# A change to a kernel

A Trainium2 kernel in raw Bass. Each change is traced through the code before it is run; then its result is given, and at the end why.

## The inputs

From the reference program:

~~~python
D_MODEL = 1024
BATCH = 1
SEQ = 512
DEPTH = 2
N_A_LAYERS = DEPTH // 2
N_B_LAYERS = DEPTH - N_A_LAYERS
D_FF = 2816
RMS_EPS = 1e-6
RWKV_HEAD_DIM = 64
RWKV_HEADS = D_MODEL // RWKV_HEAD_DIM
D_DECAY_LORA = 64
D_AAA_LORA = 64
D_MV_LORA = 32
D_GATE_LORA = 64
GN_EPS = 64e-5
DIL_GROUPS = ((128, 1), (512, 4), (2048, 16))
N_GROUPS = len(DIL_GROUPS)
ATTN_HEAD_DIM = 64
ATTN_HEADS = D_MODEL // ATTN_HEAD_DIM
Q_WIDTH = N_GROUPS * ATTN_HEADS * ATTN_HEAD_DIM
NEG_INF = -1e30
kernel_name = "rwkv7_yoco_dilated_macaron"
_drawn_inputs = setup_inputs
def setup_inputs(seed: int = 0) -> dict:
    key = jax.random.key(seed)
    ks = iter(jax.random.split(key, 40))
    f32 = jnp.float32
    D, F, NA, NB = D_MODEL, D_FF, N_A_LAYERS, N_B_LAYERS
    H, N = RWKV_HEADS, RWKV_HEAD_DIM
    def nrm(shape, scale):
        return jax.random.normal(next(ks), shape, f32) * scale
    def gain(shape):
        return 1.0 + nrm(shape, 0.02)
    def unif(shape, lo, hi):
        return jax.random.uniform(next(ks), shape, f32, lo, hi)
    return {
        "x": nrm((BATCH, SEQ, D), 1.0),
        "ffn_norm": gain((DEPTH, 2, D)),
        "ffn_w_in": nrm((DEPTH, 2, D, 2 * F), D ** -0.5),
        "ffn_w_out": nrm((DEPTH, 2, F, D), F ** -0.5),
        "mix_norm": gain((DEPTH, D)),
        "rwkv_mu": unif((NA, 6, D), 0.0, 1.0),
        "rwkv_w_rkv": nrm((NA, 3, D, D), D ** -0.5),
        "rwkv_w0": unif((NA, D), -5.0, -1.0),
        "rwkv_w1": nrm((NA, D, D_DECAY_LORA), D ** -0.5),
        "rwkv_w2": nrm((NA, D_DECAY_LORA, D), 0.1 * D_DECAY_LORA ** -0.5),
        "rwkv_a0": nrm((NA, D), 0.1),
        "rwkv_a1": nrm((NA, D, D_AAA_LORA), D ** -0.5),
        "rwkv_a2": nrm((NA, D_AAA_LORA, D), 0.5 * D_AAA_LORA ** -0.5),
        "rwkv_v0": 1.0 + nrm((NA - 1, D), 0.1),
        "rwkv_v1": nrm((NA - 1, D, D_MV_LORA), D ** -0.5),
        "rwkv_v2": nrm((NA - 1, D_MV_LORA, D), 0.5 * D_MV_LORA ** -0.5),
        "rwkv_g1": nrm((NA, D, D_GATE_LORA), D ** -0.5),
        "rwkv_g2": nrm((NA, D_GATE_LORA, D), D_GATE_LORA ** -0.5),
        "rwkv_k_k": 0.85 + nrm((NA, D), 0.05),
        "rwkv_k_a": 1.0 + nrm((NA, D), 0.05),
        "rwkv_r_k": nrm((NA, H, N), 0.1),
        "rwkv_ln_w": gain((NA, D)),
        "rwkv_ln_b": nrm((NA, D), 0.02),
        "rwkv_w_o": nrm((NA, D, D), D ** -0.5),
        "kv_norm": gain((D,)),
        "w_kv": nrm((D, 2 * Q_WIDTH), D ** -0.5),
        "k_norm": gain((N_GROUPS, ATTN_HEAD_DIM)),
        "attn_w_q": nrm((NB, D, Q_WIDTH), D ** -0.5),
        "q_norm": gain((NB, N_GROUPS, ATTN_HEAD_DIM)),
        "attn_w_o": nrm((NB, ATTN_HEADS * ATTN_HEAD_DIM, D), (ATTN_HEADS * ATTN_HEAD_DIM) ** -0.5),
    }
def setup_inputs(seed=0):
    import zlib
    import numpy as np
    out = dict(_drawn_inputs(seed))
    spreads = {}
    factors = {'ffn_norm': 3.323,
     'mix_norm': 2.884,
     'rwkv_w1': 8.0,
     'rwkv_w2': 8.0,
     'rwkv_k_k': 3.06,
     'rwkv_ln_w': 5.329,
     'rwkv_ln_b': 5.223,
     'kv_norm': 8.0,
     'k_norm': 8.0,
     'q_norm': 8.0}
    for name, (base, spread) in spreads.items():
        noise = np.random.default_rng([zlib.crc32(name.encode()), seed]).standard_normal(out[name].shape)
        drawn = base * np.exp(spread * noise) if base else spread * noise
        out[name] = __import__('jax').numpy.asarray(drawn.astype(out[name].dtype))
    for name, factor in factors.items():
        out[name] = (out[name] * factor).astype(out[name].dtype)
    return out
~~~

## The kernel

This version passes the check below. Parts that the changes do not touch are left out, as marked.

~~~python
from contextlib import ExitStack
import numpy as np
import concourse.bass as bass
from concourse import mybir
F32 = mybir.dt.float32
F32R = mybir.dt.float32r
ALU = mybir.AluOpType
ACT = mybir.ActivationFunctionType
AX = mybir.AxisListType
BF16 = mybir.dt.bfloat16
NEG = -1e30
P = 128
# ... lines 13 to 17 left out
ORDER = """
# ... lines 19 to 25 left out
    bs-1.0 state+0.1 lift+0.5 kk+2.0 inv-1.3 zs-2.5 decay-2.5 pend+0.0 ylo-1.0 gp-2.0 decay-2.6 zs-2.6
# ... lines 27 to 29 left out
EARLY = ("zwza", "tw", "ta", "dec", "undec", "pscan", "uscan", "pend", "tk", "kkp", "kk", "kka", "kp", "ara", "arr",
# ... lines 31 to 33 left out
def rwkv_steps(pairs, chunks):
# ... lines 35 to 40 left out
    for i in range(-3, pairs + 3):
        for kind, ahead, n in order:
# ... lines 43 to 45 left out
            elif q == pairs and kind in SPLIT_AT:
# ... lines 47 to 49 left out
    last = max(steps.index(("s", pairs - 1, chunks - 1)), steps.index(("gp", pairs - 2, 0)),
               steps.index(("ytp", pairs - 2, 0)))
# ... lines 52 to 56 left out
def build(nc, a, out, lo=0, upto=99):
    x_in = a["x"]
    _, T, D = x_in.shape
    KT = D // P
    FF = a["ffn_w_out"].shape[2]
    FT = FF // P
    TB = T // P
    EPS = 1e-6
    GROUPS = FT // 2
    G_CHUNKS = KT // 2
    FFN_CHUNKS = GROUPS * G_CHUNKS + FT
    assert T == 512 and D == 1024 and FT % 2 == 0 and GROUPS % 2 == 1 and (FT - 2) % SLOTS == 0
    ctx = ExitStack()
    with ctx:
# ... lines 71 to 75 left out
        psum = ctx.enter_context(nc.psum_tensor("bank", [P, 8, 512], F32))
        bank = [psum[:, i, :] for i in range(8)]
        def tensors(stack, **shapes):
            return [stack.enter_context(nc.sbuf_tensor(n, [P, *sh], dt)) for n, (sh, dt) in shapes.items()]
        CH, HD = 64, 64
        NC, UNITS = T // CH, 2 * TB
        K_SQ_AT = 3 * KT * P + 32 + KT * (T + 1) + 12 * T
        C2_GAP = K_SQ_AT - 2 * NC * 2 * CH - (5 * T + 4 * NC * (CH + 1) + 5 * CH + 40 + 4 * NC + 2 * NC * CH + T
                                              + NC * CH + 2 * NC * 2 * CH + KT * CH)
        x, w_hi, ident, ones, par, stat, umask, lmask, ident2, head_ind = tensors(
            ctx, x=((KT, T), F32), w_hi=((SLOTS, CHUNK), F32R), ident=((P,), F32), ones=((P,), F32),
            par=((256,), F32), stat=((4, 16), F32), umask=((2, P), F32), lmask=((LEVELS, CH), F32), ident2=((CH,), F32),
            head_ind=((KT, 2 * KT), F32))
        (w_raw,) = tensors(ctx, w_raw=((SLOTS, CHUNK), F32))
        with ExitStack() as c:
            units_b, inv_g, _, bk, inv_x = tensors(
                c, units_b=((2, NC, 3 * CH), F32), inv_g=((T // 2,), F32), units_gap=((3 * T // 2,), F32),
                bk=((2, NC, 2, CH), F32), inv_x=((T,), F32))
        (w_lo,) = tensors(ctx, w_lo=((SLOTS, CHUNK), F32R))
        with ExitStack() as c:
            (hid_first,) = tensors(c, hid_first=((2, 2, T), F32R))
        square, ssq, diag, rstd = tensors(
            ctx, square=((2, T), F32), ssq=((T,), F32), diag=((TB, P), F32), rstd=((T,), F32))
        HT, KP = T // 2, KT // 2
        with ExitStack() as c:
            with ExitStack() as c1:
                xg_hi, xg_lo = tensors(c1, xg_hi=((KT, T), F32R), xg_lo=((KT, T), F32R))
            (hid,) = tensors(c, hid=((FT, T), F32))
            with ExitStack() as c1:
                xa, xs = tensors(c1, xa=((KP, 2, T), F32), xs=((3, KP, HT), F32))
            with ExitStack() as c1:
                (hid_hl,) = tensors(c1, hid_hl=((2, SLOTS, T), F32R))
            xa_lo, xs_lo, xa_hi, xs_hi = tensors(
                c, xa_lo=((KP, 2, T), F32R), xs_lo=((3, KP, HT), F32R), xa_hi=((KP, 2, T), F32R), xs_hi=((3, KP, HT), F32R))
            with ExitStack() as c1:
                (wt,) = tensors(c1, wt=((SLOTS, 3, 2, P), F32))
            wt_lo, wt_hi, gate, up, part = tensors(
                c, wt_lo=((SLOTS, 3, 2, P), F32R), wt_hi=((SLOTS, 3, 2, P), F32R), gate=((2, T), F32), up=((2, T), F32),
                part=((2, 2, HT), F32))
        with ExitStack() as c:
            x_rows, par_rows = tensors(c, x_rows=((TB, D), F32), par_rows=((2, P), F32))
        with ExitStack() as c:
            with ExitStack() as c1:
                lora_wa, lora_g, _, h, mixed, mix_hi, mix_lo, k_sq = tensors(
                    c1, lora_wa=((2, KT, P), F32), lora_g=((KT, P), F32), c1_gap=((32,), F32), h=((KT, T + 1), F32), mixed=((4, T), F32),
                    mix_hi=((4, T), F32R), mix_lo=((4, T), F32R), k_sq=((KT, T), F32))
            with ExitStack() as c2:
                (tw, ta, dec, undec, resets, pcum, yt, ysq, ys, state, decayed, zs, cst, bs, units_k, ktok, inv_u, ln_w, bv,
                 _, ar, sel, ucum, kk, tk, pend) = tensors(
                    c2, tw=((T,), F32), ta=((T,), F32), dec=((NC, CH + 1), F32), undec=((NC, CH + 1), F32),
                    resets=((NC, CH + 1), F32), pcum=((NC, CH + 1), F32), yt=((T,), F32), ysq=((T,), F32), ys=((T,), F32),
                    state=((2, CH), F32), decayed=((CH,), F32), zs=((2, CH), F32), cst=((5, 8), F32),
                    bs=((4, NC), F32), units_k=((2, NC, 2 * CH), F32), ktok=((2, NC, CH), F32), inv_u=((T,), F32),
                    ln_w=((KT, CH), F32), bv=((NC, CH), F32), c2_gap=((C2_GAP,), F32), ar=((3, NC, 2, CH), F32),
                    sel=((KT, P), F32), ucum=((NC, CH + 1), F32), kk=((T,), F32), tk=((T,), F32), pend=((3, NC), F32))
            tensors(c, both=((13352 + KT * T,), F32))
            with ExitStack() as c3:
                y_hi, y_lo = tensors(c3, y_hi=((KT, T), F32R), y_lo=((KT, T), F32R))
            k_all, r_all, v2, lora_u, lora2 = tensors(
                c, k_all=((KT, T), F32), r_all=((KT, T), F32), v2=((KT, NC, CH), F32), lora_u=((2, T), F32),
                lora2=((2, D), F32))
        NG = a["k_norm"].shape[0]
        HEADS = D // HD
        with ExitStack() as c:
            with ExitStack() as c1:
                tensors(c1, xg_place=((2 * KT, T), F32))
            with ExitStack() as c2:
                values, probs, probs_t = tensors(
                    c2, values=((2, NG, TB, P), F32), probs=((2, 2, 2, 2 * P), F32), probs_t=((2, 2, 4, P), F32))
            with ExitStack() as c3:
                (spread_w,) = tensors(c3, spread_w=((2, 2, TB, 2, HD), F32))
            _, q_all = tensors(c, xg_again=((2 * KT, T), F32), q_all=((KT, NG, T), F32))
            with ExitStack() as c4:
                stage, raw, raw_sq, group_stat = tensors(
                    c4, stage=((2, 4, T), F32), raw=((TB, T), F32), raw_sq=((2, T), F32), group_stat=((4, 8 * TB), F32))
            with ExitStack() as c5:
                (keys,) = tensors(c5, keys=((2, NG, T), F32))
            with ExitStack() as c6:
                (o_hl,) = tensors(c6, o_hl=((KT, 2, T), F32R))
            (_, masks_f, masks_bf, select, onehot, penalty, sums, picked, turned, joint) = tensors(
# ... lines 156 to 160 left out
        v_dram = nc.dram_tensor("v_dram", (NG, TB, P, D), F32, kind="Internal").ap()
# ... lines 162 to 170 left out
        for name in ("kv_norm", "rwkv_w0", "rwkv_a0", "rwkv_k_k", "rwkv_k_a", "rwkv_r_k", "rwkv_ln_w", "rwkv_ln_b"):
# ... lines 172 to 174 left out
            elif name != "kv_norm":
                v = v[0]
            vectors.append((name, v))
        for i, (name, _) in enumerate(vectors):
# ... lines 179 to 205 left out
        EVENTS = dict(
            exps=2, scan=4, kk=1, tk=1, kka=1, kp=1, ar=2, bk=2, pend=1, rk=1, bs=1,
# ... lines 208 to 210 left out
        S = {name: sem(f"rwkv_{name}") for name in EVENTS}
# ... lines 212 to 215 left out
        x_landed = [sem(f"x_landed{b}") for b in range(TB)]
        par_turned = sem("par_turned")
        par_ready = sem("par_ready")
        x_turned = sem("x_turned")
# ... lines 220 to 225 left out
        x_new = sem("x_new")
        sq_ready = sem("sq_ready")
        ssq_ready = sem("ssq_ready")
        xg_hi_ready = sem("xg_hi_ready")
# ... lines 230 to 275 left out
        def load_chunk(sp, c, halves, i=None, step=0):
# ... lines 277 to 294 left out
        def split_lo(pool, c, i=None, step=0):
            s = c % SLOTS
            pool.wait_ge(w_hi_ready, plus(c + 1, i, step))
            pool.tensor_tensor(w_lo[:, s, :], w_raw[:, s, :], w_hi[:, s, :].bitcast(F32),
                               ALU.subtract).then_inc(w_lo_ready, 1)
        def split_hi_run(act, c, n):
            if n >= 2 * SLOTS:
                with act.Fori(0, n // SLOTS) as i:
                    for u in range(SLOTS):
                        split_hi(act, c + u, i, SLOTS)
                c, n = c + n // SLOTS * SLOTS, n % SLOTS
            for u in range(n):
                split_hi(act, c + u)
        def split_lo_run(pool, c, n):
            if n >= 2 * SLOTS:
                with pool.Fori(0, n // SLOTS) as i:
                    for u in range(SLOTS):
                        split_lo(pool, c + u, i, SLOTS)
                c, n = c + n // SLOTS * SLOTS, n % SLOTS
            for u in range(n):
                split_lo(pool, c + u)
        def products(pe, o, s, w0, x_hi, x_lo, start, stop):
            hi, lo = w_hi[:, s, w0:w0 + P], w_lo[:, s, w0:w0 + P]
            pe.matmul(o, hi, x_hi, start=start, stop=False)
            pe.matmul(o, hi, x_lo, start=False, stop=False)
            return pe.matmul(o, lo, x_hi, start=False, stop=stop)
        def products_turned(pe, o, s, w0, x_hi, x_lo, start, stop):
            hi, lo = w_hi[:, s, w0:w0 + 512], w_lo[:, s, w0:w0 + 512]
            pe.matmul(o, x_hi, hi, start=start, stop=False)
            pe.matmul(o, x_lo, hi, start=False, stop=False)
            return pe.matmul(o, x_hi, lo, start=False, stop=stop)
        def place(ph, m):
            return ph["order"].index(m)
        def update_dve(dve, ph):
            u, p, st = ph["update"], ph["prep"], ph["stat"]
            def new_x(i):
# ... lines 331 to 337 stand in the diff
                elif ph["order"] == IN_ORDER:
                    dve.wait_ge(out_done, ph["outs"] + i + 1)
                elif i == 3:
                    dve.wait_ge(w_used, ph["c0"] - G_CHUNKS)
                else:
                    dve.wait_ge(out_done, ph["outs"] + i + 1 - i // 4)
                dve.scalar_tensor_tensor(x[:, m], bank[m][:, :], ph["scale"], x[:, m],
                                         ALU.mult, ALU.add).then_inc(x_new, 1)
            def low(i):
                m = ph["order"][i]
                dve.wait_ge(xg_hi_ready, KT * p + i + 1)
                dve.scalar_tensor_tensor(xg_lo[:, m], x[:, m], col(ph["gain"], m), xg_hi[:, m].bitcast(F32),
                                         ALU.mult, ALU.subtract).then_inc(xg_lo_ready, 1)
            def add_squares(i):
                dve.wait_ge(sq_ready, KT * st + i + 1)
                if i == 0:
                    dve.tensor_copy(ssq[:, :], square[:, 0]).then_inc(ssq_ready, 1)
# ... lines 355 to 360 stand in the diff
                    new_x(i)
                    if i > 0:
                        low(i - 1)
                        add_squares(i - 1)
                if first:
                    low(first - 1)
# ... lines 367 to 374 stand in the diff
                if u is not None and i + ahead < KT:
                    new_x(i + ahead)
                if ph["ssq"] is not None:
                    add_squares(i)
        def update_act(act, ph, first=0, end=KT):
            u, p, st = ph["x"], ph["prep"], ph["stat"]
            for i in range(first, end):
                m = ph["order"][i]
                act.wait_ge(x_new, KT * u + i + 1)
                if ph["update"] is None:
                    act.wait_ge(w_used, ph["c0"] - QKV_CHUNKS + m // 2 + 1)
                if p is not None:
                    act.activation(xg_hi[:, m], x[:, m], ACT.Copy, scale=col(ph["gain"], m)).then_inc(xg_hi_ready, 1)
                if st is not None:
                    if KT * ph["ssq"] + i >= 2:
                        act.wait_ge(ssq_ready, KT * ph["ssq"] + i - 1)
                    act.activation(square[:, i % 2], x[:, m], ACT.Square).then_inc(sq_ready, 1)
                if u == 0 and i % 2 == 1 and i < 2 * LEAD - 2:
                    split_hi(act, i // 2 + 1)
        def columns(ph):
            return TB if ph is mix0 else 2 * TB
        def mean_square_pe(pe, ph, b):
            if b == 0:
                pe.wait_ge(ssq_ready, KT * (ph["ssq"] + 1))
                pe.wait_ge(x_new, KT * (ph["x"] + 1))
            ts = slice(b * P, (b + 1) * P) if b < TB else slice(b - TB, T, TB)
            last = pe.matmul(bank[7][:, b:b + 1], ssq[:, ts], ones[:, 0:1], start=True, stop=True)
            if b == columns(ph) - 1:
                last.then_inc(ms_ready, 1)
        def spread_squares_pe(pe, ph):
            pe.wait_ge(ssq_ready, KT * (ph["ssq"] + 1))
            pe.wait_ge(x_new, KT * (ph["x"] + 1))
            if ph["cols"] is not None:
                pe.wait_ge(var_ready, ph["cols"] + 1)
            pe.matmul(bank[7][:, :], ones[:, :], ssq[:, :], start=True, stop=True).then_inc(squares_spread, 1)
        def rstd_dve(dve, ph):
# ... lines 411 to 414 left out
            dve.tensor_scalar(rstd[:, :], bank[7][:, :], 1.0 / D, EPS, ALU.mult, ALU.add).then_inc(rstd_step, 1)
# ... lines 416 to 425 left out
        def columns_dve(dve, ph):
            st = ph["cols"]
            n = columns(ph)
            dve.wait_ge(ms_ready, st + 1)
            dve.tensor_scalar(stat[:, 0, 0:n], bank[7][:, 0:n], 1.0 / D, EPS,
                              ALU.mult, ALU.add).then_inc(var_ready, 1)
            dve.wait_ge(var_ready, st + 1)
            dve.reciprocal(stat[:, 1, 0:n], stat[:, 0, 0:n]).then_inc(inv_ready, 1)
# ... lines 434 to 436 left out
            for b in range(TB):
                dve.tensor_scalar(diag[:, b], ident[:, :], stat[:, 2, b:b + 1], None,
                                  ALU.mult).then_inc(diag_ready, 1)
        def columns_act(act, ph):
            n = columns(ph)
            act.wait_ge(inv_ready, ph["cols"] + 1)
            act.activation(stat[:, 2, 0:n], stat[:, 1, 0:n], ACT.Sqrt).then_inc(root_ready, 1)
        IN_ORDER = tuple(range(KT))
        PLAIN = 3
        TILES = FT - 2 * PLAIN
# ... lines 447 to 451 left out
        first, second = slice(0, HT), slice(HT, T)
        def seven_bank(n, m):
            return bank[4 * ((n + PLAIN) % 2) + m][:, 0:HT]
        def hid_at(f):
            return f - AHEAD if f >= AHEAD else f + FT - AHEAD
        def seven_start(ph):
            return ph["c0"] + PLAIN * G_CHUNKS
        def out_start(ph):
            return seven_start(ph) + WT_CHUNKS
        def ffn_load(sp, ph):
# ... lines 462 to 464 left out
            def group(g, js=range(G_CHUNKS)):
                for j in js:
                    load_chunk(sp, c0 + g * G_CHUNKS + j, column_halves([
# ... lines 468 to 478 left out
            def seven_tile(n, i=None):
                at = (n + 2 * PLAIN) * P
                tile = slice(at, at + P) if i is None else bass.ds(plus(at, i, 2 * P), P)
# ... lines 482 to 497 left out
            for k in range(4 * SLOTS, FT):
                f = (k + AHEAD) % FT
# ... lines 500 to 503 left out
        def weight_sums(dve, ph, q, i=None):
# ... lines 505 to 517 left out
        def weight_sums_lo(dve, ph, q, i=None):
# ... lines 519 to 523 left out
        def weight_his(act, ph, q, i=None):
# ... lines 525 to 530 left out
        def normed_dve(dve, ph):
# ... lines 532 to 534 left out
            a11, a12, a21, a22 = xa[:, :, 0, first], xa[:, :, 1, first], xa[:, :, 0, second], xa[:, :, 1, second]
# ... lines 536 to 544 left out
        def normed_places(own, summed):
            return [own[:, :, 0, first], summed[:, 0], summed[:, 1], own[:, :, 1, first], own[:, :, 0, second],
# ... lines 547 to 562 left out
        def hid_high(act, ph, k, i=None):
            base, c1 = ph["nth"] * FT, out_start(ph)
            act.wait_ge(hid_done, base + min(k + AHEAD + 1, FT) if k < AHEAD else base + FT)
# ... lines 566 to 568 left out
        def hid_low(dve, ph, k, i=None):
            base = ph["nth"] * FT
            hi, low = hid_slot(k)
            dve.wait_ge(hid_hi_ready, plus(base + k + 1, i, SLOTS))
            dve.tensor_tensor(low, hid_source(k, i), hi.bitcast(F32), ALU.subtract).then_inc(hid_lo_ready, 1)
        def ffn_act(act, ph):
            c0, base = ph["c0"], ph["nth"] * FT
# ... lines 576 to 590 left out
            def frame(n, i=None):
# ... lines 592 to 607 left out
                act.activation(gate[:, n % 2, first], seven_bank(n, C11), ACT.Silu)
# ... lines 609 to 614 left out
            normed_his(act, ph, slice(0, 2))
# ... lines 616 to 618 left out
            normed_his(act, ph, slice(2, 4))
            split_hi(act, c0 + 2 * SLOTS + 2)
            normed_his(act, ph, slice(4, 7))
# ... lines 622 to 647 left out
            for j in range(AHEAD + 3 * SLOTS, FT + LEAD):
                if c1 + j < CHUNKS:
                    split_hi(act, c1 + j)
                if j < FT:
                    hid_high(act, ph, j)
        def ffn_dve(dve, ph):
            c0, base = ph["c0"], ph["nth"] * FT
# ... lines 655 to 659 left out
            def plain_scaled(g):
                dve.wait_ge(w_used, c0 + G_CHUNKS * (g + 1))
# ... lines 662 to 670 left out
            def ups(n, i=None):
# ... lines 672 to 674 left out
                dve.tensor_tensor(up[:, f, first], seven_bank(n, C12), part[:, f, 0], ALU.add)
# ... lines 676 to 702 left out
            normed_los(dve, ph, slice(A11, S2))
            plain_times(0)
            normed_los(dve, ph, slice(S2, S3))
# ... lines 706 to 711 left out
            normed_los(dve, ph, slice(S3, A22 + 1))
# ... lines 713 to 716 left out
                for u in range(2):
                    frame(2 + u, i)
            for n in range(TILES - 2, TILES):
                frame(n)
            for k in range(2):
                hid_low(dve, ph, k)
            ups(TILES - 1)
            seven_times(TILES - 1)
            for k in range(2, AHEAD):
                hid_low(dve, ph, k)
            with dve.Fori(0, 3) as i:
                for u in range(SLOTS):
                    hid_low(dve, ph, AHEAD + u, i)
            for k in range(AHEAD + 3 * SLOTS, FT):
                hid_low(dve, ph, k)
        def ffn_pool(pool, ph):
            for c in range(ph["c0"] + LEAD, seven_start(ph)):
                split_lo(pool, c)
            c1 = out_start(ph)
            wait_lo(pool, c1 - 1)
            split_lo_run(pool, c1, min(FT + LEAD, CHUNKS - c1))
        def ffn_pe(pe, ph):
            c0, base = ph["c0"], ph["nth"] * FT
            cs, c1 = seven_start(ph), out_start(ph)
            if ph["update"] is None:
                pe.wait_ge(v_even, 2 * (KEYS_GROUPS - 1))
                pe.wait_ge(v_odd, 2 * (KEYS_GROUPS - 1))
            def group(c, g, half, first=False):
                for j in range(G_CHUNKS):
                    s = (c + j) % SLOTS
                    wait_lo(pe, c + j)
                    if j == 0 and g > 0 and base + g > 1:
                        pe.wait_ge(up_scaled, base + 2 * (g - 1))
                    for kk in range(2):
                        k = 2 * j + kk
# ... lines 752 to 764 stand in the diff
                if n == 0:
                    pe.wait_ge(normed_lo_ready, 7 * ph["nth"] + name + 1)
                for j in js:
                    c = cs + 2 * n + j
                    s = c % SLOTS
                    for e in range(2):
                        k = 2 * j + e
                        hi, lo = weight(s, e)
                        x_hi, x_lo = [normed_places(*t)[name][:, k] for t in ((xa_hi, xs_hi), (xa_lo, xs_lo))]
                        pe.matmul(o, hi, x_hi, start=start and k == 0, stop=False, skip_group_check=True)
                        pe.matmul(o, hi, x_lo, start=False, stop=False, skip_group_check=True)
                        last = pe.matmul(o, lo, x_hi, start=False, stop=k == KP - 1, skip_group_check=True)
                return last
            def own(at):
                return lambda s, e: (w_hi[:, s, e * 512 + at * P:e * 512 + (at + 1) * P],
                                     w_lo[:, s, e * 512 + at * P:e * 512 + (at + 1) * P])
            def summed(w):
                return lambda s, e: (wt_hi[:, s, w, e], wt_lo[:, s, w, e])
            b11, t3, b21, b22 = (own(at) for at in range(4))
            t1, t2, t4 = (summed(w) for w in range(3))
            def seven(n, i=None):
                def read(count):
                    pe.wait_ge(snapshot, plus(4 * (ph["nth"] * TILES + n) + count, i, 8))
                q = 2 * n
                c11, c21, c12, p5 = (seven_bank(n, m) for m in (C11, C21, C12, P5))
                wait_lo(pe, cs + q + 1, i, SLOTS)
                pe.wait_ge(hid_done, plus(base + 2 * PLAIN + (-2 if n == 0 else n - 1), i, 2))
                product(n, c11, b11, A11, start=True).then_inc(product_done, 1)
                product(n, p5, t1, S1, start=True).then_inc(product_done, 1)
                read(1)
                product(n, c21, t2, S2).then_inc(product_done, 1)
                product(n, c11, b21, A12).then_inc(product_done, 1)
                read(2)
                product(n, c21, t3, S3).then_inc(product_done, 1)
                product(n, c12, b22, S4, js=(0,))
                read(4)
                product(n, c21, t4, A22, js=(0,)).then_inc(w_used, 1)
                product(n, c12, b22, S4, js=(1,))
                product(n, c21, t4, A22, js=(1,)).then_inc(w_used, 1)
            group(c0, 0, 0, first=True)
            if ph["update"] is None:
                pe.wait_ge(v_even, 2 * KEYS_GROUPS)
                pe.wait_ge(v_odd, 2 * KEYS_GROUPS)
            for g in range(1, PLAIN):
                group(c0 + g * G_CHUNKS, g, g % 2)
            for n in range(2):
                seven(n)
            with pe.Fori(0, TILES // 2 - 1) as i:
                for u in range(2):
                    seven(2 + u, i)
            def rows(k, start=False, stop=False, i=None):
                c = c1 + k
                wait_lo(pe, c, i, SLOTS)
                pe.wait_ge(hid_lo_ready, plus(base + k + 1, i, SLOTS))
                hi, low = hid_slot(k)
                for m in (4, 5, 6, 7, 0, 1, 2, 3) if start else range(KT):
                    if start and m % 4 == 0:
                        pe.wait_ge(hid_done, base + FT - (1 if m >= 4 else 0))
                    last = products(pe, bank[m][:, :], c % SLOTS, m * P, hi, low, start, stop)
                    if stop and m < KT - 1:
                        last.then_inc(out_done, 1)
                last.then_inc(w_used, 1)
            for k in range(AHEAD):
                rows(k, start=k == 0)
            with pe.Fori(0, 3) as i:
                for u in range(SLOTS):
                    rows(AHEAD + u, i=i)
# ... lines 832 to 840 stand in the diff
            for i, v in enumerate((a["k_norm"], a["q_norm"][0])):
# ... lines 842 to 864 stand in the diff
        def start_act(act):
            rows_b = PAR_EXT - P
            split_hi(act, 0)
            act.wait_ge(par_turned, 2)
            act.activation(par[:, 0:P], bank[0][:, 0:P], ACT.Copy).then_inc(par_ready, 1)
            act.activation(par[:, P:P + rows_b], bank[1][:, 0:rows_b], ACT.Copy).then_inc(par_ready, 1)
            act.wait_ge(par_ready, 2)
        HD = 64
        PAIRS_H = D // P
        CH = 64
        NC = T // CH
        UNITS = 2 * TB
        MIX_W, MIX_A, MIX_G, MIX_K, MIX_R, MIX_V = 1, 4, 5, 2, 0, 3
        MIXES = [MIX_K, MIX_R, MIX_V]
        MIX_TILES = len(MIXES) * KT
        RING = 4
        RWKV_CONSTS = 6 + 9 + 1
        FIRST_BANKS = (3, 4, 6, 7, 5, 0, 2, 1)
        DECAY = float(np.exp(-0.5))
        def par_ext(i, n=1):
            return par[:, PAR_EXT + i:PAR_EXT + i + n]
        def one_minus_mu(j, k):
            return par_ext(j * KT + k)
        HALF = 7 * KT + NG
        def rest_of_half_ka(k):
            return par_ext(6 * KT + k)
        def half_w0(k):
            return par_ext(HALF + k)
        def half_a0(k):
            return par_ext(HALF + KT + k)
        def half_ka(k):
            return par_ext(HALF + 2 * KT + k)
        minus_decay, plus_decay = par_ext(HALF + 3 * KT), par_ext(HALF + 3 * KT + 1)
        def mix_act(act, n, c0):
            j, k, s = MIXES[n // KT], n % KT, n % RING
            act.wait_ge(h_ready, k + 1)
# ... lines 901 to 935 left out
        def before_rwkv_dve(dve, ph):
# ... lines 937 to 947 left out
            dve.wait_ge(w_used, ph["c0"] - FT)
            dve.memset(h[:, :, 0:1], 0.0).then_inc(rwkv_const, 1)
        def before_rwkv_act(act, ph):
            act.wait_ge(par_ready, 2)
            act.activation(stat[:, 3, 0:1], ones[:, 0:1], ACT.Sqrt)
        def rwkv_load(sp, ph):
# ... lines 954 to 956 left out
            sp.wait_ge(w_used, c0 - FT)
            for (_, own), name in zip(lora_places(1), ("rwkv_w1", "rwkv_a1", "rwkv_g1")):
                sp.dma_start(own, a[name][0].rearrange("(k p) n -> p k n", p=P)).then_inc(lora_landed, 16)
            sp.wait_ge(x_new, KT * (ph["x"] + 1))
# ... lines 961 to 988 left out
        def rwkv_project_act(act, ph):
            c0 = ph["c0"]
            act.wait_ge(root_ready, ph["cols"] + 1)
            act.activation(stat[:, 3, 0:1], ones[:, 0:1], ACT.Sigmoid)
# ... lines 993 to 995 left out
            for t in range(MIX_TILES):
                if t + 1 < RING:
                    mix_act(act, t + 1, c0)
                elif t >= RING:
# ... lines 1000 to 1024 left out
        def value_halves(m, odd):
            rows = slice(odd * CH, (odd + 1) * CH)
            src = bank[m][rows, :].rearrange("p (q h d) -> p q h d", h=2, d=HD)
            res = []
            for hh in range(2):
                dst = slice((1 - hh) * CH, (2 - hh) * CH)
# ... lines 1031 to 1108 left out
        def rwkv_project_pe(pe, ph):
            c0 = ph["c0"]
            pe.wait_ge(rwkv_const, RWKV_CONSTS)
            for k in range(KT):
                for n, (b, w) in enumerate(((0, lora_wa[:, 0, k]), (1, lora_g[:, k]), (2, lora_wa[:, 1, k]))):
                    pe.wait_ge(x_new, KT * ph["x"] + (n if k == 0 else k) + 1)
# ... lines 1115 to 1122 left out
            def row(i, k, ms):
# ... lines 1124 to 1127 left out
                for m in ms:
# ... lines 1129 to 1131 left out
                    elif k == 0:
# ... lines 1133 to 1156 left out
            after_read(pe, 0, "kk")
# ... lines 1158 to 1162 left out
        WORK = dict(zwza=["zw", "za"], kkp=["kk"], bsp=["bs"], un=["ub", "uk"], tu=["btok", "ktok"], ba=["ba0", "ba1"],
                    flip=["flip"], ytp=["yt"], gp=["gate"])
        work_order = [(0, "zw"), (0, "za"), (0, "kk")]
# ... lines 1166 to 1180 left out
        READS = dict(act=dict(tw=["zw"], ta=["za"], bs=["bs"], btok=["btok"], ktok=["ktok"], baa=["ba0"], ys=["yt"],
                              inv=["flip"]),
                     dve=dict(kk=["kk"], amb=["ub"], amk=["uk"], bad=["ba1"], yg=["gate"]))
        read_at = {(0, "zw"): ("act", 1), (0, "za"): ("act", 2), (0, "kk"): ("dve", 1)}
# ... lines 1185 to 1212 left out
        def head(hh):
            return slice(hh * CH, (hh + 1) * CH)
# ... lines 1215 to 1255 left out
        def half_scan(dve, out, factors, n):
            part = slice(n * NC // 2, (n + 1) * NC // 2)
# ... lines 1258 to 1277 left out
        def kkp_pe(pe, q, _):
# ... lines 1279 to 1281 left out
            work_free(pe, q, "kk")
            pe.matmul(work_bank(q, "kk")[:, :], sel[0:HD, q, :], inorms_padded,
                      start=True, stop=True).then_inc(work_done, 1)
        def kk_dve(dve, q, _):
            work_full(dve, q, "kk")
            need(dve, "kka", q - 1)
            need(dve, "ar", q - 1, 1)
            ins = dve.scalar_tensor_tensor(kk[:, :], k_all[:, q], col("rwkv_k_k", q), work_bank(q, "kk")[:, :],
                                           ALU.mult, ALU.mult)
            read_work(ins, q, "kk")
        def kka_dve(dve, q, _):
            after_read(dve, q, "kk")
            after_read(dve, q, "za")
            need(dve, "tk", q)
            done(dve.scalar_tensor_tensor(ta[:, :], ta[:, :], 1.0, kk[:, :], ALU.add, ALU.mult), "kka")
        def kp_pool(pool, q, _):
            need(pool, "tk", q)
            after_read(pool, q, "kk")
            done(pool.tensor_tensor(k_all[:, q], k_all[:, q], tk[:, :], ALU.mult), "kp")
        def ara_dve(dve, q, _):
            need(dve, "scan", q, 2)
            after_read(dve, q, "kk")
            need(dve, "y", q - 3)
            done(dve.scalar_tensor_tensor(ar[:, 2 - q % 3, :, 0, :], pcum[:, :, 0:CH], -2.0, chunks(kk[:, :]),
# ... lines 1306 to 1379 left out
        def lift_pe(pe, q, l):
# ... lines 1381 to 1386 left out
            elif l == 1:
# ... lines 1388 to 1390 left out
            for cc in range(4):
                for v in range(2):
                    for hh in range(2):
                        c = 4 * v + cc
                        cols = slice(cc * 32, (cc + 1) * 32)
                        if l == 0:
                            pe.matmul(bank[LEVEL_BANK + v][head(hh), cols], am_b(q)[head(hh), c, 0:CH],
                                      blocks(ident2[head(hh), :], 0, 0), start=cc == 0, stop=False)
                        else:
                            last = pe.matmul(bank[LEVEL_BANK + hh][head(v), cols], am_b(q)[head(hh), c, 0:CH],
# ... lines 1401 to 1426 left out
        def flip_pe(pe, q, l):
# ... lines 1428 to 1433 left out
            src = ident[:, :] if l == 0 else blocks(ident[:, :], l, 1)
# ... lines 1435 to 1679 left out
        STEP_DVE = dict(pscan=pscan_dve, uscan=uscan_dve, kk=kk_dve, kka=kka_dve, ara=ara_dve,
# ... lines 1681 to 1683 left out
        def pool_masks(pool):
# ... lines 1685 to 1690 left out
            chain(pool.tensor_tensor(ident2[:, :], ident[:, 0:CH], ident[:, CH:P], ALU.add))
# ... lines 1692 to 1722 left out
        def rwkv_act(act, ph):
            rwkv_project_act(act, ph)
            for kind, q, n in steps:
                if kind == "wohi":
                    split_hi(act, ph["c0"] + 3 * KT + n)
                elif kind in STEP_ACT:
# ... lines 1729 to 1737 left out
        def rwkv_pool(pool, ph):
# ... lines 1739 to 1748 left out
            for kind, q, n in steps:
# ... lines 1750 to 1753 left out
                elif kind in STEP_POOL:
# ... lines 1755 to 1757 left out
        def rwkv_pe(pe, ph):
# ... lines 1759 to 1776 left out
            for kind, q, n in steps:
# ... lines 1778 to 1780 left out
                elif kind in STEP_PE:
# ... lines 1782 to 1789 left out
        COLS = 512
        HALVES = D // COLS
# ... lines 1792 to 1797 left out
        def rs_col(g, b):
            return stat[:, 2, (TB if g else 0) + b:(TB if g else 0) + b + 1]
# ... lines 1800 to 1803 left out
        def qkv_source(kind, g, hf, j):
            w, first = (a["attn_w_q"][0], 0) if kind == "q" else (a["w_kv"], 0 if kind == "k" else NG * D)
            first += g * D + hf * COLS
            return [(w[(2 * j + kk) * P:(2 * j + kk + 1) * P, first:first + COLS],
                     lambda slot, kk=kk: slot[:, kk * COLS:(kk + 1) * COLS]) for kk in range(2)]
# ... lines 1809 to 1820 left out
        def store_group(sp, ph, gi):
# ... lines 1822 to 1828 left out
            elif kind == "v":
# ... lines 1830 to 1857 left out
        def turn_group_pe(pe, ph, gi):
# ... lines 1859 to 1861 left out
            for b in range(TB):
                pe.wait_ge(group_normed, TB * n + b + 1)
                for r in range(4):
                    last = pe.transpose(bank[4 * (gi % 2) + b][:, r * P:(r + 1) * P], raw[:, b, r * P:(r + 1) * P],
                                        ident[:, :])
                last.then_inc(group_turned, 1)
        def qkv_pe(pe, ph):
            for gi, grp in enumerate(ph["groups"]):
                for j in range(QKV_CHUNKS):
                    c = ph["c0"] + gi * QKV_CHUNKS + j
                    wait_lo(pe, c)
                    for kk in range(2):
                        k = 2 * j + kk
# ... lines 1875 to 1878 left out
                        for b in range(TB):
                            if k == 0:
                                if gi == 0:
                                    pe.wait_ge(x_new, KT * ph["x"] + b + 1)
                                banks_free(pe, ph, gi, b)
                                if gi == 1 and b == TB - 1:
                                    pe.wait_ge(var_ready, ph["cols"] + 1)
                                    if ph["groups"] is KV_GROUPS:
                                        pe.wait_ge(rstd_step, 2 * ph["rstd"] + 1)
                            ts = slice(b * P, (b + 1) * P)
                            last = products_turned(pe, bank[4 * (gi % 2) + b][:, :], c % SLOTS, kk * COLS,
                                                   xg_hi[:, k, ts], xg_lo[:, k, ts], k == 0, k == KT - 1)
                            if gi == 0 and j == 2:
                                mean_square_pe(pe, ph, kk * TB + b)
# ... lines 1893 to 1903 left out
        def qkv_act(act, ph):
            act.wait_ge(root_ready, ph["cols"] + 1)
# ... lines 1906 to 2004 left out
        def qkv_pool(pool, ph):
# ... lines 2006 to 2011 left out
            pool.wait_ge(x_new, KT * (ph["x"] + 1))
# ... lines 2013 to 2038 left out
        def attn_consts_dve(dve):
# ... lines 2040 to 2046 left out
            chain(dve.tensor_reduce(onehot[:, :], ident[:, :].rearrange("p (j r) -> p r j", r=TB), AX.X, ALU.add))
# ... lines 2048 to 2075 left out
        def load_wo(sp, ph, j):
            k, first = j % SLOTS * 2, 0 if j >= SLOTS else COLS
            load_chunk(sp, ph["c0"] + len(Q_GROUPS) * QKV_CHUNKS + j, [
                (a["attn_w_o"][0, (k + kk) * P:(k + kk + 1) * P, first:first + COLS],
                 lambda slot, kk=kk: slot[:, kk * COLS:(kk + 1) * COLS]) for kk in range(2)])
        def score_bank(i, hh):
            return bank[2 * (i % 2) + hh]
        def scores_pe(pe, i):
# ... lines 2084 to 2089 left out
            for b in (2 * half, 2 * half + 1):
                blk = slice(b * P, (b + 1) * P)
# ... lines 2092 to 2095 left out
                for g, (k0, k1) in parts:
                    at = (b % 2) * 256 + (P if g == 2 or f == 0 and b == 0 else 0)
                    for hh in range(2):
                        rows = slice(hh * HD, (hh + 1) * HD)
# ... lines 2100 to 2103 left out
        def key_blocks(i, first, last):
            q, f, half = UNITS_A[i]
            return (max(first, 1) if f == 0 and half == 0 else first), last
        def block_columns(i, e):
            n0, n1 = key_blocks(i, 2 * e, 2 * e + 2)
            return slice((n0 - 2 * e) * P, (n1 - 2 * e) * P), slice(n0 * P, n1 * P)
        def turn_pe(pe, i):
            for hh in range(2):
# ... lines 2112 to 2114 left out
                for n in range(*key_blocks(i, 0, 4)):
                    last = pe.transpose(bank[4 + hh][:, n * P:(n + 1) * P],
                                        probs[:, i % 2, hh, n // 2, n % 2 * P:n % 2 * P + P], ident[:, :])
                last.then_inc(turn_done[hh], 1)
        def pv_pe(pe, i):
# ... lines 2120 to 2128 left out
            for e in range(2):
                b = 2 * half + e
                for kb in range(2):
                    if f == 0 and b == 0 and kb == 0:
                        continue
                    for hh in range(2):
                        cols = slice(hh * HD, (hh + 1) * HD)
                        v = values[:, q % 2, 0, b - 1 + kb, cols] if f == 0 else values[:, q % 2, 1 + kb, b, cols]
                        last = pe.matmul(bank[6 + f][cols, b * P:(b + 1) * P], v, probs_t[:, i % 2, hh, 2 * e + kb],
                                         start=kb == 0 or (f == 0 and b == 0), stop=kb == 1)
            last.then_inc(pv_done, 1)
        def spread_weights_pe(pe, q):
# ... lines 2141 to 2145 left out
            for f in range(2):
                for b in range(TB):
                    last = pe.transpose(bank[2 * (q % 2) + f][:, b * P:(b + 1) * P],
                                        spread_w[:, q % 2, f, b].rearrange("p h d -> p (h d)"), ident[:, :])
# ... lines 2150 to 2157 left out
        def pick_dve(dve, n):
            h0, h1, at, to = BATCHES[n]
            cols = 2 * (h1 - h0)
            dve.wait_ge(converted, n + 1)
            for b in range(TB):
                dve.tensor_tensor(picked[:, b, at:at + cols], bank[to][:, b * P:b * P + TB * cols].rearrange(
                    "p (r c) -> p c r", r=TB), onehot[:, :].unsqueeze(1).to_broadcast([P, cols, TB]), ALU.mult
                    ).then_inc(picked_done, 1)
        def differences_dve(dve, n):
            h0, h1, at, _ = BATCHES[n]
            cols = 2 * (h1 - h0)
            neg0, neg1 = sums[:, 0, :, 0, h0:h1], turned[:, :, at:at + h1 - h0]
            dve.wait_ge(picked_done, TB * (n + 1))
            dve.tensor_reduce(turned[:, :, at:at + cols], picked[:, :, at:at + cols, :], AX.X, ALU.add).then_inc(merged, 1)
# ... lines 2172 to 2195 left out
        def attn_pe(pe, ph):
# ... lines 2197 to 2215 left out
            def wo_row(j, kk, k, m0):
                wait_lo(pe, c0 + j)
                for m in range(m0, m0 + 4):
                    last = products(pe, bank[m][:, :], (c0 + j) % SLOTS, kk * COLS + m % 4 * P,
# ... lines 2220 to 2222 left out
                if kk == 1:
# ... lines 2224 to 2299 left out
        def attn_dve(dve, ph):
# ... lines 2301 to 2327 left out
            def low(q):
                dve.wait_ge(o_hi_ready, q + 1)
                dve.tensor_tensor(o_hl[:, q, 1], q_all[:, q, 0], o_hl[:, q, 0].bitcast(F32),
                                  ALU.subtract).then_inc(o_lo_ready, 1)
            for q in range(PAIRS_H):
# ... lines 2333 to 2336 left out
                if q > 0:
                    low(q - 1)
# ... lines 2339 to 2344 left out
            low(PAIRS_H - 1)
# ... lines 2346 to 2350 left out
        def end_pe(pe, ph):
            for m in range(KT):
                pe.wait_ge(x_new, KT * ph["x"] + m + 1)
                for b in range(TB):
                    last = pe.transpose(bank[m][:, b * P:(b + 1) * P], x[:, m, b * P:(b + 1) * P], ident[:, :])
                last.then_inc(y_turned, 1)
        def turned_rows(m):
            return x_rows[:, :, m * P:(m + 1) * P], bank[m][:, :].rearrange("p (b d) -> p b d", d=P)
# ... lines 2359 to 2365 left out
        def end_store(sp, ph):
            for m0, m1 in STORES:
# ... lines 2368 to 2370 left out
                cols = slice(m0 * P, m1 * P)
                sp.dma_start(out[0].rearrange("(b p) n -> p b n", p=P)[:, :, cols], x_rows[:, :, cols]).then_inc(y_stored, 16)
# ... lines 2373 to 2389 left out
        c, u, p, st, ssqs, cols, rstds, outs, ffns, before = 0, 0, 0, 0, 0, 0, 0, 0, 0, None
        for ph in plan:
# ... lines 2392 to 2398 left out
            ph["stat"] = st if ph["stats"] else None
# ... lines 2400 to 2402 left out
            ph["cols"] = cols if ph["stats"] and "n" not in ph else None
            cols += ph["cols"] is not None
# ... lines 2405 to 2438 left out
        def _(act):
            start_act(act)
            for ph in plan:
# ... lines 2442 to 2446 left out
                if ph["cols"] is not None:
                    columns_act(act, ph)
                elif ph["stat"] is not None:
# ... lines 2450 to 2453 left out
        def _(dve):
            for ph in plan:
# ... lines 2456 to 2458 left out
                if ph["cols"] is not None:
                    columns_dve(dve, ph)
                elif ph["stat"] is not None:
# ... lines 2462 to 2484 left out
~~~

## The check

Each version is built for the chip and then run in the instruction-level simulator with its race detector on. The run must end, and the outputs must be finite and agree with the reference within bounds. A version can fail by a data race, a semaphore race, a deadlock, NaN or inf, wrong values, a read of memory that it has not written, or a refusal by the build. The simulator fills memory that was never written with NaN and refuses most reads of bytes that still belong to an earlier tile.

## Change 1, to the kernel above

~~~diff
--- before.py
+++ after.py
@@ -331,7 +331,7 @@
                 m = ph["order"][i]
                 if u == 0:
                     dve.wait_ge(x_turned, i + 1)
-                    dve.tensor_copy(x[:, m], bank[m][:, :]).then_inc(x_new, 1)
+                    dve.tensor_copy(x[:, m], bank[4 + m % 4][:, :]).then_inc(x_new, 1)
                     return
                 if i == KT - 1:
                     dve.wait_ge(w_used, ph["c0"])
@@ -355,6 +355,17 @@
                     return
                 dve.wait_ge(ssq_ready, KT * ph["ssq"] + i)
                 dve.tensor_tensor(ssq[:, :], ssq[:, :], square[:, i % 2], ALU.add).then_inc(ssq_ready, 1)
+            if u == 0:
+                for i in range(0, KT, 2):
+                    for m in (i, i + 1):
+                        new_x(m)
+                    if i == 0:
+                        dve.wait_ge(par_ready, 2)
+                    for m in (i, i + 1):
+                        low(m)
+                    for m in (i, i + 1):
+                        add_squares(m)
+                return
             first, ahead = (0, 4) if ph["order"] == IN_ORDER else (4, 2)
             if u is not None:
                 for i in range(first):
@@ -367,8 +378,6 @@
                     add_squares(first - 1)
                 for i in range(first, first + ahead):
                     new_x(i)
-                if u == 0:
-                    dve.wait_ge(par_ready, 2)
             for i in range(first, KT):
                 if p is not None:
                     low(i)
@@ -752,13 +761,17 @@
                         if first:
                             pe.wait_ge(xg_lo_ready, KT * ph["prep"] + place(ph, k) + 1)
                         for m in range(4):
-                            if first and k == 0:
+                            if first and k == 0 and c0 == 0:
+                                pe.wait_ge(par_ready, 2)
+                            elif first and k == 0:
                                 pe.wait_ge(x_new, KT * ph["x"] + place(ph, m) + 1)
                             if half == 1 and k == 0 and m == 3:
                                 pe.wait_ge(rstd_step, 2 * ph["rstd"] + 1)
                             last = products(pe, bank[4 * half + m][:, :], s, kk * 512 + m * P,
                                             xg_hi[:, k], xg_lo[:, k], k == 0, k == KT - 1)
-                        if first and ph["stat"] is not None and j == 2 and kk == 0:
+                        if first and c0 == 0 and kk == 0 and j < KT // 2 - 1:
+                            turn_x(pe, j + 1)
+                        if first and ph["stat"] is not None and j == (3 if c0 == 0 else 2) and kk == 0:
                             spread_squares_pe(pe, ph)
                     last.then_inc(w_used, 1)
             def product(n, o, weight, name, js=(0, 1), start=False):
@@ -832,9 +845,11 @@
             for k in range(AHEAD + 3 * SLOTS, FT):
                 rows(k, stop=k == FT - 1)
         def start_load(sp, load_chunks):
-            for b in range(TB):
-                sp.dma_start(x_rows[:, b, :], x_in[0, b * P:(b + 1) * P, :]).then_inc(x_landed[b], 16)
+            def columns_of_x(i):
+                cols = slice(i * 2 * P, (i + 1) * 2 * P)
+                sp.dma_start(x_rows[:, :, cols], x_in[0].rearrange("(b p) n -> p b n", p=P)[:, :, cols]).then_inc(x_landed[i], 16)
             load_chunks(range(1))
+            columns_of_x(0)
             for first, n, v in PAR_LOADS:
                 sp.dma_start(par_rows[first % P:first % P + n * KT, first // P, :],
                              v.rearrange("(k p) -> k p", p=P)).then_inc(par_landed, 16)
@@ -842,23 +857,29 @@
                 row = PAR_QK - P + i * NG
                 for half in range(2):
                     sp.dma_start(par_rows[row:row + NG, 1, half * HD:(half + 1) * HD], v).then_inc(par_landed, 16)
-            load_chunks(range(1, G_CHUNKS))
+            columns_of_x(1)
+            load_chunks(range(1, 2))
+            for i in range(2, KT // 2):
+                columns_of_x(i)
+            load_chunks(range(2, G_CHUNKS))
         def start_pool(pool):
             pool.memset(ident[:, :], 0.0).then_inc(id_zero, 1)
             pool.wait_ge(id_zero, 1)
             pool.affine_select(out=ident[:, :], in_=ident[:, :], compare_op=ALU.not_equal, fill=1.0, base=0,
                                pattern=[[-1, P]], channel_multiplier=1).then_inc(const_ready, 1)
             pool.memset(ones[:, :], 1.0).then_inc(const_ready, 1)
+        def turn_x(pe, i):
+            pe.wait_ge(x_landed[i], 16)
+            for m in (2 * i, 2 * i + 1):
+                if m >= 4:
+                    pe.wait_ge(x_new, m - 3)
+                for b in range(TB):
+                    last = pe.transpose(bank[4 + m % 4][:, b * P:(b + 1) * P], x_rows[:, b, m * P:(m + 1) * P], ident[:, :])
+                last.then_inc(x_turned, 1)
         def start_pe(pe):
             pe.wait_ge(const_ready, 2)
-            for m in range(KT):
-                for b in range(TB):
-                    if m == 0:
-                        pe.wait_ge(x_landed[b], 16)
-                    last = pe.transpose(bank[m][:, b * P:(b + 1) * P], x_rows[:, b, m * P:(m + 1) * P], ident[:, :])
-                last.then_inc(x_turned, 1)
+            turn_x(pe, 0)
             pe.wait_ge(par_landed, 16 * (len(PAR_LOADS) + 4))
-            pe.wait_ge(x_new, 2)
             rows_b = PAR_EXT - P
             pe.transpose(bank[0][:, 0:P], par_rows[:, 0, :], ident[:, :]).then_inc(par_turned, 1)
             pe.transpose(bank[1][:, 0:rows_b], par_rows[0:rows_b, 1, :], ident[0:rows_b, 0:rows_b]).then_inc(par_turned, 1)
~~~

### Trace

**Step 1. The hunks in order.**
- `new_x`, `u == 0`: the copy reads `bank[4 + m % 4]` instead of `bank[m]`. Touches `x`, banks 4 to 7, `x_turned`, `x_new`.
- `update_dve`: a new `u == 0` block works in pairs (two `new_x`, two `low`, two `add_squares`), with a `par_ready` wait in the first pair. The old `u == 0` wait is removed.
- `group` in `ffn_pe`: for `c0 == 0` the `x_new` wait before banks 0 to 3 becomes `par_ready >= 2`. `turn_x(pe, j + 1)` runs after k = 0, 2, 4. The spread of squares moves from j = 2 to j = 3.
- `start_load`: `x_rows` arrives by 256-column pieces over all four row blocks. The parameter loads come after piece 0. Chunk loads are interleaved.
- `turn_x` is new and `start_pe` calls only `turn_x(pe, 0)`. The wait `x_new, 2` is gone, and the per-block `x_landed` waits are replaced.

**Step 2. Banks 4 to 7 as a ring.** Tiles 0 to 3 go to banks 4 to 7, and tiles 4 to 7 to the same banks again. Before m = 4 stands `pe.wait_ge(x_new, m - 3)`, that is 1, so the copy of tile 0 out of bank 4 has completed. m = 7 waits for 4. The copy of m reads `bank[4 + m % 4]` after `x_turned >= m + 1`. The ring is ordered.

**Step 3. Banks 0 to 3.** The parameter transposes write banks 0 and 1, which no x transpose uses any more, so dropping `x_new, 2` loses nothing there. ACT reads banks 0 and 1 and raises `par_ready` to 2. The first products wait for `par_ready >= 2`. No conflict remains.

**Step 4. Bank 7 and group 1.** `spread_squares_pe` at j = 3 waits for `ssq_ready` 8 and `x_new` 8, so bank 7 has been read by then. Group 1 writes banks 4 to 6 later on the same queue, behind that wait, and bank 7 behind `rstd_step`. Those waits cover both.

**Step 5. Can the new order deadlock?** First trip: `turn_x(0)` gives `x_turned` 2, and DVE gives `x_new` 2. The parameter path gives `par_ready` 2, ACT writes `xg_hi` 0 and 1, and `low(0)` and `low(1)` follow. PE runs k = 0, then `turn_x(1)` feeds tiles 2 and 3. Middle: k = 2 needs `xg_lo_ready` 3, which needs `x_turned` 4, already issued at j = 0; `turn_x(2)` then needs `x_landed[2]` and `x_new` 1 and 2. Last: `turn_x(3)` at j = 2 feeds tiles 6 and 7 before k = 6 at j = 3, and `ssq_ready` 8 is reachable before the spread. ACT's square i = 2 needs `ssq_ready` 1, given in the first DVE pair; i = 4 needs 3, given in the second. The printed waits contain no cycle. The body of `split_hi` and the value of `LEAD` are left out; chunks 0 to 3 are still all loaded.

**Step 6. Shapes of the new loads.** `x_rows[:, :, cols]` is [128, 4, 256], and the source, rearranged as `p b n`, matches. `KT // 2` = 4 pieces use the four `x_landed` semaphores, each raised once by 16. The destination partitions are in dim 0. Legal.

**Step 7. Where do the `x_rows` bytes lie, now that they live longer?** `xg_hi, xg_lo` are the first tensors opened in an `ExitStack` after `rstd`. That stack closes, and `x_rows, par_rows` are the first in the next stack. Both start at the same base B. The later `xg_place` and `xg_again` placeholders of `2 * KT * T` use that same base, which confirms the overlay. `xg_hi` is 8 * 512 * 4 = 16384 bytes per partition and `x_rows` is 4 * 1024 * 4 = 16384 bytes. So `xg_hi` and `x_rows` are the same bytes, and `par_rows` lies at the start of `xg_lo`.

`xg_hi[:, 0]` covers bytes 0 to 2047, which are `x_rows[:, 0, 0:512]`: block 0 of tiles 0 to 3. `xg_hi[:, 1]` covers `x_rows[:, 0, 512:1024]`: block 0 of tiles 4 to 7.

**Step 8. What kept these apart before?** In the old `start_pe` all eight tiles were transposed before the parameter transposes. `start_act` waits for `par_turned, 2` and `par_ready, 2` before ACT reaches `update_act`. By the Trainium skill's TensorE page, matmuls (a transpose is one) start and complete in program order, so `par_turned` 2 meant that all of `x_rows` had been read. It had also landed, because of the `x_landed` waits. Hence no `xg_hi` write could touch live rows.

**Step 9. What holds now?** Before the parameter transposes PE does only `turn_x(pe, 0)`, which waits for `x_landed[0]` alone. `par_ready` 2 then releases ACT's `xg_hi[:, 0]` write once `x_new` is 1.
- SP issues `columns_of_x(1)` after the parameter loads, writing `x_rows[:, :, 256:512]`, with no printed wait on ACT. Its block 0 part is bytes 1024 to 2047, inside `xg_hi[:, 0]`.
- ACT's write to those bytes waits for neither `x_landed[1]` nor any later piece.

Does an indirect chain order them? `x_new` 1 comes from `x_turned` 1, hence `x_landed[0]`; `par_ready` comes from `par_landed`. The parameter DMAs are issued before `columns_of_x(1)`, so their completion says nothing about it. The Trainium skill's DMA page also says that DMAs on one queue are not ordered in completion. ACT's `split_hi(act, 0)` can depend only on chunk 0, issued earlier still. So a DMA write and an ACT write on the same bytes are unordered. PE's k = 0 products, reading `xg_hi[:, 0]`, and DVE's `low(0)` are equally unordered with that DMA.

**Step 10. Even with favourable timing.** `turn_x(1)` runs after the k = 0 products, which need `xg_lo_ready` 1 and so a finished `xg_hi[:, 0]`. It then reads `x_rows[:, 0, 256:512]`. If the DMA landed first, those bytes hold scaled x of tile 0. If it landed after, the k = 0 products may have read raw x. Tiles 4 to 7 of block 0 meet the same with `xg_hi[:, 1]` against `columns_of_x(2)` and `columns_of_x(3)`. Values would be wrong either way, but finite.

**Step 11. `par_rows` against `xg_lo`.** DVE writes `xg_lo[:, 0]` after `par_ready` 2, when the parameter transposes have completed. No fault.

**Step 12. Weighing.** Bank reuse, semaphore counts and progress hold. The overlay of `x_rows` on `xg_hi` lost the ordering that the parameter transposes used to give. The unordered pair exists on every schedule, so the race detector should report it before the outputs are compared. Wrong values would come second. The forecast is a data race in SBUF between the later x-column DMAs and ACT's `xg_hi` writes.

Verdict before the run: it fails with a data race (chance of passing: 4 in 100).

### Result

The version failed with a data race.

~~~text
RaceCondition: Single-core race (core 0)
WRITE(xg_hi) without proper synchronization with prior op WRITE(x_rows) that updates x_landed1 to 16, but this WRITE only waited on x_landed1 >= 0. The prior op is SDMA packets on HWDGE queue of SP (qSPDynamicHW) engines 0,1,2,3,4,5,6,7,8,9,10,11,12,13,14,15 (#18 on engine 0).
Prior Instruction I-70 :  SP DMACopy out=[dt.float32@x_rows_set+256:[[4096, 128], [1024, 4], [1, 256]]] in=[dt.float32@in_x_set+256:[[1024, 128], [131072, 4], [1, 256]]] queue=qSPDynamicHW mode=Copy oob_is_err=True cce_op=AluOpType.bypass single_packet=False ant_dge_precooked=True  update:S[x_landed1]+=16
Current Instruction I-2067 : ACT Activation wait:S[x_new]>=1 out=[dt.float32r@xg_hi_set:[[4096, 128], [1, 512]]] in=[dt.float32@x_set:[[4096, 128], [1, 512]], 0, dt.float32@par_set:[[256, 128], [1, 1]], 0] func=ActivationFunctionType.Copy  update:S[xg_hi_ready]++1
~~~

## Trying a fix

Step 9 found this: I-70 is `columns_of_x(1)`, writing `x_rows` at column 256 and raising `x_landed1`; I-2067 is the ACT write of `xg_hi[:, 0]`, which waited on that semaphore for 0. Moving `x_rows` past `xg_hi` and `xg_lo` also mends the other pieces.

~~~diff
--- before.py
+++ after.py
@@ -114,5 +114,6 @@
                 part=((2, 2, HT), F32))
         with ExitStack() as c:
-            x_rows, par_rows = tensors(c, x_rows=((TB, D), F32), par_rows=((2, P), F32))
+            _, x_rows, par_rows = tensors(
+                c, x_rows_gap=((2 * KT, T), F32), x_rows=((TB, D), F32), par_rows=((2, P), F32))
         with ExitStack() as c:
             with ExitStack() as c1:
~~~

With 8192 words skipped, `x_rows` and `par_rows` end at word 12544, inside the span of `hid` and `xa`, so the space total should not grow. They now lie over the top of `hid` and the start of `xa`, which likely are written only after DVE has copied all eight tiles. At the end `x_rows` is written after `y_turned`, behind the last products. The risk is an early writer on a left-out line, or a fault hidden until now. Chance of passing: 85 in 100.

The patched version passed the check.

The patched version passed, so in the simulator the new place is free of races and within space. It was not run on a chip. The patch cures the fault: `x_rows` and `xg_hi` no longer share bytes, no wait is added, and no printed part of the change or its overlap is given up. That `hid` and `xa` are written after the eight copies was a guess at left-out lines, which the pass supports.

## Why change 1 failed

The rule comes from the code: tensors opened first in successive `ExitStack`s, with nothing left open in between, lie on the same bytes, and here only waits keep the users of `xg_hi` and `x_rows` apart. Each write of `xg_hi` must therefore come after the pieces of `x_rows` on its own bytes have landed and been transposed; for `xg_hi[:, 0]` these are pieces 0 and 1. Before the change all eight x transposes preceded the parameter transposes that raise `par_turned`, and ACT waits for that.

A chip would be harmed: the DMA can overwrite scaled x that PE reads again in later groups, or ACT can destroy rows not yet transposed. On a chip: not run.

The trace in hindsight. Step 7 decided it, by computing that `xg_hi` and `x_rows` share bytes; step 8 found the ordering the old code supplied and step 9 the missing one. Step 5 left the `split_hi` body and `LEAD` open. The patched version keeps the bank ring, the moved spread, the new loads and the `turn_x` waits unchanged, so its pass bears out steps 2 to 6 for the simulator. Step 10's wrong values were never seen, since the race was reported first.

To carry over. When a load or its readers are moved later so as to overlap with compute, work out which buffers share the staging buffer's bytes, and check that each write to those bytes is still ordered after the pieces that lie on them have landed and been read.
